# A change to a kernel

A Trainium2 kernel in raw Bass. Each change is traced through the code before it is run; then its result is given, and at the end why.

## The inputs

From the reference program:

~~~python
D_MODEL = 1024
BATCH = 1
SEQ = 256
DEPTH = 1
EPS = 1e-6
NEG = -1e30
A_HEADS = 8
A_KV_HEADS = 2
A_HEAD_DIM = 64
WINDOW = 128
BLOCK = 128
N_BUCKETS = 32
MAX_DISTANCE = 128
B_HEADS = 8
Q_LORA = 384
KV_LORA = 256
NOPE_DIM = 64
ROPE_DIM = 32
V_DIM = 64
ROPE_THETA = 10000.0
A_WIDTH = A_HEADS * A_HEAD_DIM
B_WIDTH = B_HEADS * V_DIM
MIX_WIDTH = A_WIDTH + B_WIDTH
IN_SPLITS = (A_WIDTH, A_KV_HEADS * A_HEAD_DIM, A_KV_HEADS * A_HEAD_DIM, Q_LORA, KV_LORA, ROPE_DIM)
IN_WIDTH = sum(IN_SPLITS)
N_EXPERTS = 16
EXPERT_FF = 1024
CAPACITY_FACTOR = 2
DEPTH_2 = 2
N_MIXERS = 2
S5_GROUP = 16
S5_GROUPS = D_MODEL // S5_GROUP
S5_STATE = 64
S5_CHUNK = 128
DT_MIN = 1e-3
DT_MAX = 1e-1
FOX_HEADS = 16
FOX_HEAD_DIM = D_MODEL // FOX_HEADS
Q_BLOCK = 128
FGATE_B_LO = 2.0
FGATE_B_HI = 6.0
D_FF = 2816
CONV_W = 3
N_S5 = (DEPTH_2 + 1) // 2
N_FOX = DEPTH_2 // 2
_drawn_inputs = setup_inputs
def setup_inputs(seed=0):
    out = dict(first_inputs(seed))
    for name, value in second_inputs(seed + 1).items():
        if name != "x":
            out[name + "_2"] = value
    return out
def setup_inputs(seed=0):
    import zlib
    import numpy as np
    out = dict(_drawn_inputs(seed))
    spreads = {}
    factors = {'a_sink': 8.0,
     'norm_g_2': 8.0,
     'ada_b_2': 5.599,
     's5_lam_re_2': 64.0,
     's5_lam_im_2': 64.0,
     's5_log_dt_2': 64.0,
     's5_b_re_2': 64.0,
     's5_b_im_2': 64.0,
     's5_c_re_2': 64.0,
     's5_c_im_2': 64.0,
     'ffn_conv_b_2': 8.0,
     'final_g_2': 32.78}
    for name, (base, spread) in spreads.items():
        noise = np.random.default_rng([zlib.crc32(name.encode()), seed]).standard_normal(out[name].shape)
        drawn = base * np.exp(spread * noise) if base else spread * noise
        out[name] = __import__('jax').numpy.asarray(drawn.astype(out[name].dtype))
    for name, factor in factors.items():
        out[name] = (out[name] * factor).astype(out[name].dtype)
    return out
~~~

## The kernel

This version passes the check below. Parts that the changes do not touch are left out, as marked.

~~~python
from contextlib import ExitStack
import concourse.bass as bass
import numpy as np
from concourse import mybir
F32 = mybir.dt.float32
I32 = mybir.dt.int32
F32R = mybir.dt.float32r
ALU = mybir.AluOpType
ACT = mybir.ActivationFunctionType
AX = mybir.AxisListType
ds = bass.ds
P = 128
D = 1024
T = 256
NT = T // P
NC = D // P
# ... lines 17 to 25 left out
BUCKETS, MAX_DISTANCE = 32, 128
# ... lines 27 to 31 left out
Z_W = Z_KR + ROPE
Z_COLS = [(0, 512), (512, 512), (1024, Z_W - 1024)]
LINE = 2 * T - 1
NE = 16
# ... lines 36 to 41 left out
DFF = 2816
NF = DFF // P
LAYERS = 4
SLOTS = 6
SLOT = 4096
ADA_STEPS = LAYERS * 6
COLS = {}
def _layout():
    at = 0
    for name, n in [("ln1", 8), ("ln2", 8), ("cq", 3), ("ckv", 2), ("outg", 8), ("norm", 32), ("s5d", 8),
                    ("convw", 2 * 3 * NF), ("convb", 2 * NF), ("adab", LAYERS * 24), ("c", 8), ("lre", PAIRS),
# ... lines 53 to 62 left out
def constants():
# ... lines 64 to 79 left out
    half = BUCKETS // 2
    exact = half // 2
    n = np.abs(rel)
    large = exact + np.floor(np.log(np.maximum(n, 1) / exact) / np.log(MAX_DISTANCE / exact) * (half - exact)
                             + 1e-6).astype(int)
    bucket = np.where(rel > 0, half, 0) + np.where(n < exact, n, np.minimum(large, half - 1))
# ... lines 86 to 95 left out
def weight_plan():
    order, slot_of, nth, before, high_slot = [], {}, {}, {}, {}
    uses, holds, at = [0] * SLOTS, [None] * SLOTS, 0
    def load(name, n=1, times=1, apart=False, to=None):
        nonlocal at
        at = at if to is None else to
        first = sum(k[0] == name for k in order)
        for i in range(first, first + n):
            order.append((name, i))
            slot_of[name, i], nth[name, i], before[name, i] = at, uses[at], [holds[at]]
            holds[at] = (name, i)
            uses[at] += times
            at = (at + 1) % SLOTS
            if apart:
                high_slot[name, i] = at
# ... lines 111 to 133 stand in the diff
    return order, slot_of, nth, before, high_slot
def released(name, i):
    if name == "w_in":
        return "z_mm", 2 * (i + 1)
    if name == "ada":
        return "ada_mm", i + 1
# ... lines 140 to 143 left out
    if name == "expert":
        return "expert_mm", SLOTS * (NE - 1) + i + 1
    if name == "s5":
        return ("u_mm", "glu_mm", "s5out_mm")[i // 2], 2 * (i % 2 + 1)
    if name == "fox":
        return ("fox_mm", 2 * (i + 1)) if i < 6 else ("foxout_mm", 2 * (i - 5))
# ... lines 150 to 156 stand in the diff
    order, slot_of, nth_of, before, high_slot = weight_plan()
    line_dram = nc.dram_tensor("bias_line", [AH, BANK], F32).ap()
    with ExitStack() as ctx:
        def sb(name, shape, dt=F32):
            return ctx.enter_context(nc.sbuf_tensor(name, shape, dt))
        sems = {}
        def S(name):
            if name not in sems:
                sems[name] = ctx.enter_context(nc.semaphore(name))
            return sems[name]
        ps = ctx.enter_context(nc.psum_tensor("ps", [P, 8, BANK], F32))
        with nc.sbuf_tensor("ring", [P, SLOTS, SLOT], F32) as ring:
            pass
        ringr = sb("ring_parts", [P, SLOTS, SLOT], F32R)
        X = sb("X", [P, NT, D])
        with nc.sbuf_tensor("XH", [P, 2 * NT * D], F32) as XH:
# ... lines 173 to 175 left out
        XNr = XHr[:, 0:NT * D].rearrange("p (c t) -> p c t", c=NC)
        HT = XH[:, NT * D:2 * NT * D].rearrange("p (c t) -> p c t", c=NC)
# ... lines 178 to 194 left out
        with nc.sbuf_tensor("W", [P, WN], F32) as W:
# ... lines 196 to 207 left out
        def C(name, i=0):
            a, n = COLS[name]
            assert i < n
            return pc[:, a + i:a + i + 1]
# ... lines 212 to 304 left out
        to = Bt_[:, 0:1024].rearrange("p (s k q j) -> p s k q j", s=2, k=2, q=4)
# ... lines 306 to 317 left out
        GB = adaS[:, :, :].rearrange("p b n -> p (b n)")
        apd = XNf[:, 0:516].rearrange("p (b t) -> p b t", b=2)
        cv = XNf[:, 516:516 + 2 * T].rearrange("p (b t) -> p b t", b=2)
        sl = XNf[:, 1028:1028 + 2 * T].rearrange("p (b t) -> p b t", b=2)
        fg = kc[:, CONST["mask"][0]:CONST["mask"][0] + D]
        def low_at(at):
# ... lines 324 to 330 stand in the diff
        GallR = SPLIT[:, 6 * D:6 * D + NT * BANK].rearrange("p (t n) -> p t n", t=NT)
        (GBx, fqT_, fkT_, fv_, nf_, ft_, PT2_) = carve(D, NC * T, NC * T, NT * D, FH * 384, 4 * T, 2 * BANK)
        fqT = fqT_.rearrange("p (c t) -> p c t", c=NC)
        fkT = fkT_.rearrange("p (c t) -> p c t", c=NC)
        fv = fv_.rearrange("p (t n) -> p t n", t=NT)
        nf = nf_.rearrange("p (h j) -> p h j", h=FH)
# ... lines 337 to 339 left out
        def filled_at(name, i, more=0):
            return more * 16 + 16 * (nth_of[name, i] + 1)
        APART = [("s5", i) for i in range(6)] + [("fox", i) for i in range(8)]
        def apart_high(act, n):
            name = APART[n]
            act.wait_ge(filled_sem[slot_of[name]], filled_at(*name))
            act.activation(ringr[:, high_slot[name], :], ring[:, slot_of[name], :], ACT.Copy
                           ).then_inc(S("w_high"), 1)
        def apart_low(eng, n, half):
            name = APART[n]
            a = slice(half * SLOT // 2, (half + 1) * SLOT // 2)
            eng.wait_ge(S("w_high"), n + 1)
# ... lines 352 to 357 stand in the diff
        FOX_U = [(0, 0), (0, 1), (1, 0), (1, 1)]
        def score(h, n):
            o = (h // 2 % 2) * T
            return ps[:, 2 * (h // 4) + h % 2, o:o + n]
        def half_unit(s):
            u = s // 2
            t, half = FOX_U[u - 4] if u >= 4 else (u % 2, u // 2)
            return u, t, half, P * (t + 1) if u >= 4 else T
        class Chain:
# ... lines 367 to 383 left out
            def wait(self, value):
                self.eng.wait_ge(self.sem, value)
# ... lines 386 to 393 left out
        def _(sp):
            for t in range(NT):
                sp.dma_start(X[:, t, :], x[0, t * P:(t + 1) * P, :]).then_inc(S(f"x{t}_loaded"), 16)
            def begin(name, i):
                for past in before[name, i]:
                    if past:
                        sem, value = released(*past)
                        sp.wait_ge(S(sem), value)
                return slot_of[name, i]
            def load(s, n, src):
                sp.dma_start(ring[:, s, 0:n], src).then_inc(filled_sem[s], 16)
# ... lines 405 to 407 left out
            def expert(e, first):
                for j in range(SLOTS):
                    if first:
                        s = begin("expert", j)
                    else:
                        s = slot_of["expert", j]
                        sp.wait_ge(S("expert_mm"), e * SLOTS + (j + 1 - SLOTS))
                    load(s, SLOT, block(expert_src[j // 2], e * 2 + j % 2))
            def ffn_tiles(k, i, first):
                for b in range(2):
                    for name, n, src, parts in ((f"up{k}", 2048, (up0, up1)[k], ("up_low",)),
                                                (f"down{k}", 1024, (dn0, dn1)[k], ("down_low",))):
                        if first:
                            s = begin(name, b)
                        else:
                            s = slot_of[name, b]
                            for part in parts:
                                sp.wait_ge(S(part), i * 2 + (NF * k + b - 1))
                        load(s, n, src[ds(i * 2 + b, 1)].rearrange("a p n -> p (a n)"))
# ... lines 427 to 434 stand in the diff
                    load(begin(name, i), (3 * 768, 2 * 1024)[i], (w_qb, w_kvb)[i])
                elif name == "w_o":
                    load(begin(name, i), SLOT, block(w_o, i))
                elif name == "expert" and i == 0:
                    expert(0, True)
                    with sp.Fori(1, NE) as e:
                        expert(e, False)
                elif name == "s5":
                    load(begin(name, i), SLOT, block((s5_in, s5_glu, s5_out)[i // 2], i % 2))
                elif name == "up0" and i == 0:
                    ffn_tiles(0, 0, True)
                    with sp.Fori(1, NF // 2) as i2:
                        ffn_tiles(0, i2, False)
                elif name == "fox":
                    load(begin(name, i), SLOT, block(fox_in, i) if i < 6 else block(fox_out, i - 6))
                elif name == "up1" and i == 0:
                    ffn_tiles(1, 0, True)
                    with sp.Fori(1, NF // 2) as i2:
                        ffn_tiles(1, i2, False)
            for t in range(NT):
                sp.wait_ge(S("final"), t + 1)
                sp.dma_start(out[0, t * P:(t + 1) * P, :], XN[:, t, :]).then_inc(S("out_written"), 16)
            sp.wait_ge(S("out_written"), 16 * NT)
        @block.tensor
        def _(pe):
            def filled(name, i, more=0):
                s = slot_of[name, i]
                pe.wait_ge(filled_sem[s], filled_at(name, i, more))
                return ring[:, s, :]
            def mm(o, l, r, a, z_, **kw):
                return pe.matmul(o, l, r, start=a, stop=z_, skip_group_check=True, **kw)
# ... lines 466 to 482 left out
            def ht_ready(k):
                pe.wait_ge(S("ht_act"), k + 1)
                pe.wait_ge(S("ht_dve"), k + 1)
            def first_ready(k):
                pe.wait_ge(S("ht_act"), k + 1)
                pe.wait_ge(S("ht_low0"), SPLIT_TURNS.index(k) + 1)
            def second_ready(k):
                pe.wait_ge(S("ht_dve"), k + 1)
            def ada_product(n, w):
                w = w.rearrange("p (c n) -> p c n", c=NC)
                for c in range(NC):
                    j = c % 4
                    last = mm(ps[32 * j:32 * j + 32, 7, :], silc[:, c:c + 1].to_broadcast([P, 32]), w[:, c, :],
                              c < 4, c >= 4, tile_position=(0, 32 * j))
                last.then_inc(S("ada_mm"), 1)
            def ada_turn(n, b, bank):
                pe.wait_ge(S("ada_copied"), n + 1)
                for k in range(4):
                    last = mm(ps[:, bank, k:k + 1], adaS[:, b, k * P:k * P + P], K("sel1"), True, True)
                last.then_inc(S("ada_turned"), 1)
            def ada_first(n):
                w = filled("ada", n)
# ... lines 505 to 509 left out
            def parts(name, i):
                if name == "w_o":
                    pe.wait_ge(S("wo_low"), i + 1)
                else:
                    for half in range(2):
                        pe.wait_ge(S(f"w_low{half}"), APART.index((name, i)) + 1)
                return [ringr[:, s, :].rearrange("p (c n) -> p c n", c=NC) for s in (high_slot[name, i],
                                                                                     slot_of[name, i])]
            def rows_by_parts(name, i, lh, ll, banks, sem, turned=None):
                wh, wl = parts(name, i)
                for t in range(NT):
                    for c in range(NC):
                        if turned is not None and t == 0 and c == NC // 2:
                            second_ready(turned)
                        for j, (l, w) in enumerate(((lh, wh), (ll, wh), (lh, wl))):
                            last = mm(ps[:, banks[t], :], l[:, c, t * P:t * P + P], w[:, c, :], c + j == 0,
                                      c == NC - 1 and j == 2)
                    last.then_inc(S(sem), 1)
            def features(name, i, rh, rl, banks, sem, second_half=None, turned=None):
                wh, wl = parts(name, i)
                for f in range(4):
                    for c in range(NC):
                        if second_half and f == 0 and c == 4:
                            pe.wait_ge(S(second_half), 2)
                        if turned is not None and f == 0 and c == 4:
                            second_ready(turned)
                        for j, (w, h) in enumerate(((wh, rh), (wl, rh), (wh, rl))):
                            last = mm(ps[:, banks[f // 2], (f % 2) * T:(f % 2) * T + T],
                                      w[:, c, f * P:f * P + P], h[:, c, :], c + j == 0, c == NC - 1 and j == 2)
                    if f % 2:
                        last.then_inc(S(sem), 1)
            def gate_rows(layer, banks):
                for c in range(NC):
                    last = mm(ps[:, banks[c // 4], (c % 4) * P:(c % 4) * P + P],
                              mod[:, layer, 16 + c:17 + c].to_broadcast([P, P]), ident, True, True)
# ... lines 545 to 556 stand in the diff
                    mm(ps[0:AH, 6, 0:LINE], rb[:, :], K("onehot", BUCKETS + 1), True, True
                       ).then_inc(S("line_mm"), 1)
            ada_first(0)
            pe.wait_ge(S("z_copied"), 6)
            pe.wait_ge(S("line_copied"), 1)
            pe.wait_ge(S("za_normed"), 1)
# ... lines 563 to 587 left out
            wq = filled("qkvb", 0)[:, 0:3 * 768].rearrange("p (c n) -> p c n", c=3)
            for t in range(NT):
                for n in range(2):
                    for c in range(3):
                        last = mm(ps[:, 2 * t + n, 0:384], cT[:, c, t * P:t * P + P],
# ... lines 593 to 595 left out
            wk = filled("qkvb", 1)[:, 0:2 * 1024].rearrange("p (c n) -> p c n", c=2)
            pe.wait_ge(S("ka_copied"), 1)
            for t in range(NT):
                for n in range(2):
                    if t == 1 and n == 1:
                        pe.wait_ge(S("qkv_copied"), 1)
                    for c in range(2):
                        last = mm(ps[:, (4, 5, 6, 0)[2 * t + n], :], cT[:, 3 + c, t * P:t * P + P],
# ... lines 604 to 621 left out
            def scores(s):
                u, t, half, n = half_unit(s)
                for h in range(4 * (s % 2), 4 * (s % 2) + 4):
                    o = score(h, n)
                    if u < 2:
                        mm(o, qTa[0:AD, h, t * P:t * P + P], kTa[0:AD, h // 4, :], True, False)
                        last = mm(o, K("anti"), Lb[:, h, P * (1 - t):P * (1 - t) + T], False, True)
                    elif u < 4:
                        last = mm(o, qTb[0:BQ, h, t * P:t * P + P], kTb[0:BQ, h, :], True, True)
                    else:
                        f, r = (8 * half + h) // 2, h % 2
                        last = mm(o, fqT[64 * r:64 * r + 64, f, t * P:t * P + P],
# ... lines 634 to 646 left out
            def outputs(g):
                u, t, half, n = half_unit(g // 2)
# ... lines 649 to 652 left out
                for hh in range(2):
                    h = 2 * (g % 4) + hh
                    for kb in range(n // P):
# ... lines 656 to 659 left out
                        else:
                            a = 512 * half + 64 * h
                            v = fv[:, kb, a:a + 64]
                        o = (2 * hh + kb) * P
                        last = mm(ps[:, 6, 64 * h:64 * h + 64], pt[:, g % 2, o:o + P], v, kb == 0,
# ... lines 665 to 693 left out
            first_ready(1)
            for i in range(2):
                rows_by_parts("w_o", i, XNr, wol, ((4, 5), (6, 0))[i], "wo_mm", turned=None if i else 1)
# ... lines 697 to 701 left out
            ht_ready(2)
            for t in range(NT):
                for c in range(NC):
                    last = mm(ps[:, 4, t * NE:t * NE + NE], HT[:, c, t * P:t * P + P], wr[:, c, :], c == 0, c == 7)
# ... lines 706 to 717 left out
            for c in range(NC):
                if c == 7:
                    pe.wait_ge(S("xe_copied"), 1)
                for t in range(NT):
                    for part in (xgh, xgl):
                        last = mm(ps[:, c % 7, :], part[:, t * D + c * P:t * D + c * P + P], GallR[:, t, :],
# ... lines 724 to 726 left out
            pe.wait_ge(S("ada_kept"), ADA_FIRST)
            def expert(i, b):
                def at(per, add):
                    return i * (2 * per) + (b * per + add)
                def grouped(j, lhs, bank, first):
                    w = filled("expert", j, i * 2 + b).rearrange("p (c n) -> p c n", c=4)
                    for n in range(2):
                        for c in range(4):
                            last = mm(ps[32 * c:32 * c + 32, bank + n, :], lhs[:, c, :],
# ... lines 736 to 746 left out
                for s_, (src, sem) in enumerate(((Gs, "g_copied"), (Us, "u_copied"))):
# ... lines 748 to 785 left out
            def bu(ct):
# ... lines 787 to 789 left out
                for k in range(2):
                    for n in range(SL):
                        for q in range(4):
                            r = slice(32 * q, 32 * q + 32)
                            last = mm(ps[:, q, k * TJ:k * TJ + TJ], Bst[r, ct % 2, k, n, :],
                                      uP[r, ct, SL - 1 - n, :], n == 0, n == SL - 1, tile_position=(32 * q, 0))
                last.then_inc(S("bu_mm"), 1)
            def near(ct):
# ... lines 798 to 800 left out
                for n in range(SL):
                    w = (SL - n) * TJ
                    mm(ps[:, 4 + ct % 2, n * TJ:T], Kx[:, ct % 2, n, :], uT[:, ct, 0:w], n == 0, False)
            def far(ct):
                pe.wait_ge(S("st_ready"), 2 * ct + 2)
                pe.wait_ge(S("rot_out"), ct + 1)
                for n in range(SL):
                    for k in range(2):
                        for q in range(4):
                            last = mm(ps[32 * q:32 * q + 32, 4 + ct % 2, n * TJ:n * TJ + TJ],
# ... lines 811 to 813 left out
            def ada_step(k):
                if k:
                    ada_turn(ADA_FIRST + k - 1, (k - 1) % 2, 6)
                if k < ADA_STEPS - ADA_FIRST:
                    ada_product(ADA_FIRST + k, filled("ada", ADA_FIRST + k))
# ... lines 819 to 833 left out
            for i in range(2):
                features("s5", 2 + i, XNr, yl, (2 * i, 2 * i + 1), "glu_mm", None if i else "y_low")
            pe.wait_ge(S("y2_ready"), 4)
            pe.wait_ge(S("gate_copied"), 1)
            for i in range(2):
                rows_by_parts("s5", 4 + i, y2h, y2l, (4 + 2 * i, 5 + 2 * i), "s5out_mm")
            def ffn(k, turned):
                turn(turned)
                for b in range(4, 8):
                    mm(ps[:, b, :], zb[0:1, 0:P], zb[0:1, :], True, False)
                def up(i, b, first=False):
                    pe.wait_ge(S("up_low"), i * 2 + (NF * k + b + 1))
                    for a in range(2):
                        for c in range(NC):
                            if first and a == 0 and c == NC // 2:
                                second_ready(turned)
                            for j, (w, h) in enumerate(((uh, HTh), (ul, HTh), (uh, HTl))):
                                last = mm(ps[:, b, a * T:a * T + T], w[:, b, a, c * P:c * P + P], h[:, c, :],
                                          c + j == 0, c == NC - 1 and j == 2)
                    last.then_inc(S("up_mm"), 1)
                def down(i, b, closing=False):
                    pe.wait_ge(S("down_low"), i * 2 + (NF * k + b + 1))
                    pe.wait_ge(S("g_ready"), i * 2 + (NF * k + b + 1))
                    for n in range(2):
                        for t in range(NT):
                            for g, w in ((gh, dh), (gl, dh), (gh, dl)):
                                last = mm(ps[:, 4 + 2 * n + t, :], g[:, b, t * P:t * P + P],
# ... lines 861 to 866 left out
                def closed(b):
                    mm(ps[:, b, :], zb[0:1, 0:P], zb[0:1, :], False, True).then_inc(S("ffn_mm"), 1)
                first_ready(turned)
                up(0, 0, True)
                gate_rows(2 * k + 1, (2, 3))
                with pe.Fori(0, NF // 2 - 1) as i:
# ... lines 873 to 876 left out
                up(NF // 2 - 1, 1)
                down(NF // 2 - 1, 0)
                down(NF // 2 - 1, 1, True)
            ffn(0, 4)
            turn(5)
            first_ready(5)
            for i in range(2):
                features("fox", i, XNr, foxl, (2 * i, 2 * i + 1), "fox_mm", turned=None if i else 5)
            for i in range(2):
                features("fox", 2 + i, XNr, foxl, (4 + 2 * i, 5 + 2 * i), "fox_mm")
            pe.wait_ge(S("fk_copied"), 1)
            for c in range(NC):
                last = mm(ps[0:FH, 4, 0:T], wf[:, c, :], HT[:, c, :], c == 0, c == NC - 1)
            last.then_inc(S("f_mm"), 1)
            pe.wait_ge(S("fq_copied"), 4)
            for i in range(2):
                rows_by_parts("fox", 4 + i, XNr, foxl, (2 * i, 2 * i + 1), "fox_mm")
# ... lines 894 to 899 left out
            for j in range(FH // 2):
                if j >= 2:
                    pe.wait_ge(S("nf_ready"), j - 1)
                for h in range(2):
                    last = mm(ps[:, 6 + j % 2, h * T:h * T + T],
# ... lines 905 to 913 left out
            first_ready(6)
# ... lines 915 to 918 left out
        def _(act):
# ... lines 920 to 928 left out
            def root(k, before, value, scaled=True):
# ... lines 930 to 935 left out
                if scaled:
                    act.wait_ge(S("rs_ready"), k + 1)
                    for half, done in ((0, "xn_first1"), (1, "xn_normed1")):
                        a = slice(half * BANK, half * BANK + BANK)
                        act.activation(XN[:, 1, a], X[:, 1, a], ACT.Copy, scale=rs[:, 1:2]).then_inc(S(done), 1)
            def features_in(k, scale, bias, split=None):
                for c in range(4):
                    act.wait_ge(S("xn_turned"), 4 * k + c // 2 + 1)
                    last = act.activation(HT[:, c, :], ps[:, c // 2, (c % 2) * T:(c % 2) * T + T],
                                          ACT.Identity if bias else ACT.Copy,
                                          **({"bias": bias(c)} if bias else {}), scale=scale(c) if scale else 1.0)
                if split:
                    own(last)
                    act.wait_ge(S("xn_turned"), 4 * k + 4)
                    last = act.activation(split[0][:, 0:4, :], HT[:, 0:4, :], ACT.Copy)
                last.then_inc(S("ht_act"), 1)
                if split:
                    act.wait_ge(S("ht_wide"), SPLIT_TURNS.index(k) + 1)
                    act.activation(split[0][:, 4:8, :], HT[:, 4:8, :], ACT.Copy).then_inc(S("ht_high"), 1)
            def ada_copy(n, b):
                act.wait_ge(S("ada_mm"), n + 1)
                act.activation(adaS[:, b, :], ps[:, 7, :], ACT.Copy).then_inc(S("ada_copied"), 1)
            def ada_keep(n, dst, bank):
                act.wait_ge(S("ada_turned"), n + 1)
                act.activation(dst, ps[:, bank, 0:4], ACT.Copy).then_inc(S("ada_kept"), 1)
            def ada_keep_first(n):
                ada_keep(n, modraw[:, n // 6, 4 * (n % 6):4 * (n % 6) + 4], 7)
            def exponentials(s):
                u, t, half, n = half_unit(s)
# ... lines 965 to 969 left out
                    src = score(h, n) if u < 4 else Pex[:, h, 0:n]
                    act.activation(Pex[:, h, 0:n], src, ACT.Exp, bias=ngm[:, u, h:h + 1], scale=scale,
                                   accum_out=den[:, u, h:h + 1]).then_inc(S("exp_done"), 1)
                if u < 2 and s % 2:
                    act.activation(snk[:, u, :], snk[:, u, :], ACT.Exp).then_inc(S("sink_exp"), 1)
# ... lines 975 to 982 stand in the diff
                    act.activation(rs13[:, :, 0:10], ss13[:, :, 0:10], ACT.Sqrt).then_inc(S("z_std"), 1)
                for t in range(NT):
                    act.wait_ge(S("z_mm"), 2 * n + t + 1)
                    act.activation(z[:, t, a:a + w], ps[:, 2 * n + t, 0:w], ACT.Copy).then_inc(S("z_copied"), 1)
                if n == 0:
                    act.wait_ge(S("line_mm"), 1)
                    act.activation(lineS[:, 0:LINE], ps[0:AH, 6, 0:LINE], ACT.Copy).then_inc(S("line_copied"), 1)
# ... lines 990 to 997 left out
            for g in range(4):
                act.wait_ge(S("qa_turned"), g + 1)
                t, h = g // 2, 4 * (g % 2)
                act.activation(qTa[0:AD, h:h + 4, t * P:t * P + P],
                               ps[0:AD, g, :].rearrange("p (h t) -> p h t", h=4), ACT.Copy,
                               scale=C("aq")[0:AD]).then_inc(S("qa_copied"), 1)
            ada_keep_first(0)
            for j in range(5):
                act.wait_ge(S("c_turned"), j // 2 + 1)
                act.activation(cT[:, j, :], ps[:, (5, 6, 0)[j // 2], (j % 2) * T:(j % 2) * T + T], ACT.Copy,
                               scale=C("cq", j) if j < 3 else C("ckv", j - 3)).then_inc(S("c_copied"), 1)
            ada_copy(1, 1)
            for g in range(8):
# ... lines 1011 to 1015 left out
                if g < 4:
                    act.activation(qb[:, t, 384 * n:384 * n + 384], ps[:, g, 0:384],
                                   ACT.Copy).then_inc(S("qkv_copied"), 1)
                else:
                    act.activation(kv[:, t, BANK * n:BANK * n + BANK], ps[:, (4, 5, 6, 0)[g - 4], :],
                                   ACT.Copy).then_inc(S("qkv_copied"), 1)
# ... lines 1022 to 1025 left out
            for g in range(4):
                act.wait_ge(S("qb_turned"), g + 1)
                t, h = g // 2, 4 * (g % 2)
                act.activation(qTb[0:BQ, h:h + 4, t * P:t * P + P],
                               ps[0:BQ, g, :].rearrange("p (h t) -> p h t", h=4), ACT.Copy,
                               scale=C("qbg")[0:BQ]).then_inc(S("qb_copied"), 1)
# ... lines 1032 to 1049 left out
            features_in(1, lambda c: C("outg", c), None, (XNr, wol))
# ... lines 1051 to 1058 left out
            act.wait_ge(S("ada_kept"), ADA_FIRST)
            act.dma_start(adaS[:, :, :].rearrange("p k n -> p (k n)"), braw).then_inc(S("b_loaded"), 16)
            features_in(2, lambda c: C("ln2", c), None)
            act.wait_ge(S("xn_turned"), 12)
            act.activation(xgh, XNf, ACT.Copy).then_inc(S("rows_high"), 1)
# ... lines 1064 to 1068 left out
            for c in range(NC):
                act.wait_ge(S("xe_mm"), c + 1)
                act.activation(xeA[:, c, :], ps[:, c % 7, :], ACT.Copy, scale=C("ln2", c)
                               ).then_inc(S("xe_copied"), 1)
            def expert(i, b):
# ... lines 1074 to 1076 left out
                act.activation(Gs.rearrange("p (b n) -> p b n", b=2), ps[:, 0:2, :],
                               ACT.Copy).then_inc(S("g_copied"), 1)
                act.wait_ge(S("sct_mm"), at(1, 1))
                act.activation(ScT[:, :], ps[:, 7, 0:T], ACT.Copy).then_inc(S("sct_copied"), 1)
# ... lines 1081 to 1083 left out
                act.activation(Ys[:, 0:BANK], ps[:, 5, :], ACT.Copy).then_inc(S("y0_copied"), 1)
                if b:
                    act.wait_ge(S("table_mm"), i + 1)
                    act.activation(Bt_[:, ds(i * BANK, BANK)], ps[:, 7, :], ACT.Copy
# ... lines 1088 to 1091 left out
            def cst(ct):
                if ct >= 2:
                    act.wait_ge(S("cy_mm"), ct - 1)
                for g in range(2):
                    h = slice(64 * g, 64 * g + 64)
                    last = act.activation(Cst[h, ct % 2, :, :, 16 * g:16 * g + 16].rearrange("p q m c -> p (q m) c"),
                                          O[h, 4 * ct:4 * ct + 4, :, :, :].rearrange("p q k n c -> p (q k n) c"),
                                          ACT.Copy)
                last.then_inc(S("st_ready"), 1)
            def bst(ct):
                if ct >= 2:
                    act.wait_ge(S("bu_mm"), ct - 1)
                for g in range(2):
                    last = act.activation(Bst[:, ct % 2, :, :, 64 * g:64 * g + 64].rearrange("p k n s -> p (k n) s"),
                                          Bt[:, ct, :, :], ACT.Copy, scale=K("mask2")[:, g:g + 1])
# ... lines 1107 to 1110 left out
            features_in(3, lambda c: gsc[:, 0, c:c + 1], lambda c: mod[:, 0, c:c + 1], (XNr, s5l))
# ... lines 1112 to 1116 left out
            for j in range(4):
                act.wait_ge(S("u_mm"), j + 1)
                for c in range(2):
                    last = act.activation(uP[:, 2 * j + c, :, :],
                                          ps[:, 4 + j, c * T:c * T + T].rearrange("p (j i) -> p i j", i=SL), ACT.Copy)
                last.then_inc(S("u_copied5"), 1)
            def ada_step(k):
                if k:
                    ada_keep(ADA_FIRST + k - 1, modraw[:, 2 + (k - 1) // 6, 4 * ((k - 1) % 6):4 * ((k - 1) % 6) + 4], 6)
                if k < ADA_STEPS - ADA_FIRST:
                    ada_copy(ADA_FIRST + k, k % 2)
            for ct in range(NC):
# ... lines 1129 to 1135 left out
                act.activation(HT[:, ct, :].rearrange("p (j i) -> p i j", i=SL),
# ... lines 1137 to 1140 left out
                if ct == 4:
                    act.activation(XNr[:, 0:4, :], HT[:, 0:4, :], ACT.Copy).then_inc(S("y_high"), 1)
# ... lines 1143 to 1145 left out
            act.activation(XNr[:, 4:8, :], HT[:, 4:8, :], ACT.Copy).then_inc(S("y_high"), 1)
            apart_high(act, 4)
            act.wait_ge(S("gate_mm"), 1)
            act.activation(GBs.rearrange("p (b n) -> p b n", b=2), ps[:, 6:8, :], ACT.Copy
# ... lines 1150 to 1156 left out
            def ffn(k, turned, layer, roots):
                def up_high(i, b, first=False):
                    name = f"up{k}"
                    act.wait_ge(filled_sem[slot_of[name, b]], filled_at(name, b, i))
                    if not first:
                        act.wait_ge(S("up_mm"), i * 2 + (NF * k + b - 1))
                    act.activation(uh[:, b], ring[:, slot_of[name, b], 0:2048].rearrange("p (a n) -> p a n", a=2),
                                   ACT.Copy).then_inc(S("up_high"), 1)
                def down_high(i, b, first=False):
                    name = f"down{k}"
                    act.wait_ge(filled_sem[slot_of[name, b]], filled_at(name, b, i))
                    if not first:
                        act.wait_ge(S("down_mm"), i * 2 + (NF * k + b - 1))
                    act.activation(dh[:, b, :], ring[:, slot_of[name, b], 0:D], ACT.Copy
# ... lines 1171 to 1173 left out
                features_in(turned, lambda c: gsc[:, layer, c:c + 1], lambda c: mod[:, layer, c:c + 1],
# ... lines 1175 to 1178 left out
                act.activation(GB.rearrange("p (b n) -> p b n", b=2), ps[:, 2:4, :], ACT.Copy
                               ).then_inc(S("gate_copied"), 1)
                def tiles(i, ups, first=False):
                    for b in range(2):
                        act.wait_ge(S("up_mm"), i * 2 + (NF * k + b + 1))
                        act.activation(apd[:, b, 2:2 + T], ps[:, b, 0:T], ACT.Copy).then_inc(S("a_copied"), 1)
                        act.wait_ge(S("conv_done"), i * 2 + (NF * k + b + 1))
# ... lines 1186 to 1193 left out
                with act.Fori(1, NF // 2 - 1) as i:
                    tiles(i, True)
                tiles(NF // 2 - 1, False)
# ... lines 1197 to 1199 left out
            features_in(5, lambda c: gsc[:, 2, c:c + 1], lambda c: mod[:, 2, c:c + 1], (XNr, foxl))
            apart_high(act, 7)
            for j in range(4):
                act.wait_ge(S("fox_mm"), j + 1)
                act.activation(fqT[:, 2 * j:2 * j + 2, :], ps[:, j, :].rearrange("p (c t) -> p c t", c=2),
                               ACT.Copy, scale=float(FD) ** -0.5).then_inc(S("fq_copied"), 1)
# ... lines 1206 to 1212 left out
            for j in range(4):
                act.wait_ge(S("fox_mm"), 9 + j)
                n, t = j // 2, j % 2
                act.activation(fv[:, t, BANK * n:BANK * n + BANK], ps[:, j, :], ACT.Copy
# ... lines 1217 to 1222 left out
            act.activation(GBx.rearrange("p (b n) -> p b n", b=2), ps[:, 0:2, :], ACT.Copy
                           ).then_inc(S("gate_copied"), 1)
            features_in(6, None, None, (oh, foxl))
            act.wait_ge(S("scores_mm"), 16)
            act.dma_start(fg, final_g.partition_broadcast(P)).then_inc(S("fg_loaded"), 16)
            ffn(1, 7, 3, 5)
            root(6, "x_gated", 4, False)
        @block.gpsimd
# ... lines 1231 to 1236 stand in the diff
                own(pool.tensor_copy(ringr[:, high, :], ring[:, raw, :]))
                tt(ringr[:, raw, :], ring[:, raw, :], ringr[:, high, :].bitcast(F32), ALU.subtract
                   ).then_inc(S("wo_low"), 1)
            pool.wait_ge(S("s5a"), 2)
            def pairs(x):
                return x.rearrange("p (a q) -> p a q", q=4).unsqueeze(3)
            def squared(fc, fs, nc_, ns_):
# ... lines 1244 to 1246 left out
                own(tt(b, a, b, ALU.subtract))
# ... lines 1248 to 1251 left out
            def doubled(m):
                bc, bs = (pairs(tk[:, k, :]).to_broadcast([P, NC, 4, m]) for k in (10, 11))
                lo, hi = slice(0, m), slice(m, 2 * m)
# ... lines 1255 to 1257 left out
                own(tt(Ec[:, :, :, hi], Ec[:, :, :, hi], t1, ALU.subtract))
# ... lines 1259 to 1269 left out
            tt(xgl, XNf, xgh.bitcast(F32), ALU.subtract).then_inc(S("rows_low"), 1)
# ... lines 1271 to 1280 left out
            for n in range(2, 5):
# ... lines 1282 to 1285 left out
                own(tt(PW[:, 0, n, :], a, b, ALU.subtract))
# ... lines 1287 to 1294 left out
            def table(ct):
                r = slice(4 * ct, 4 * ct + 4)
                def power(x, n):
                    return x[:, 0:n, r].unsqueeze(3).to_broadcast([P, n, 4, S5C])
                def raw(k):
# ... lines 1300 to 1303 left out
                tt(t1, raw(0), power(PW[:, 0], SL), ALU.mult)
                own(tt(t2, raw(1), power(PW[:, 1], SL), ALU.mult))
                own(tt(Bc[:, 0], t1, t2, ALU.subtract))
                tt(t1, raw(0), power(PW[:, 1], SL), ALU.mult)
                own(tt(t2, raw(1), power(PW[:, 0], SL), ALU.mult))
# ... lines 1309 to 1317 left out
                own(tt(ow[:, 0], t1, t2, ALU.subtract))
                tt(t1, out(0), power(NP, 5), ALU.mult)
                own(tt(t2, out(1), power(PW[:, 0], 5), ALU.mult))
                own(tt(ow[:, 1], t1, t2, ALU.subtract))
# ... lines 1322 to 1352 left out
            for ct in range(NC):
                decay(ct)
                kx(ct)
                if ct >= 6:
                    for half in range(2):
                        apart_low(pool, ct - 4, half)
# ... lines 1359 to 1364 left out
            for n in (12, 13):
                for half in range(2):
                    apart_low(pool, n, half)
        @block.vector
        def _(v):
# ... lines 1370 to 1380 left out
            def normed(k):
                for half, done in ((0, "xn_first"), (1, "xn_normed")):
                    a = slice(half * BANK, half * BANK + BANK)
                    ts(XN[:, 0, a], X[:, 0, a], rs[:, 0:1], None, ALU.mult).then_inc(S(done), 1)
            def features_in(k, scale, bias, split=None):
                for c in range(4, 8):
                    v.wait_ge(S("xn_turned"), 4 * k + c // 2 + 1)
                    src = ps[:, c // 2, (c % 2) * T:(c % 2) * T + T]
                    if scale is None:
                        last = v.tensor_copy(HT[:, c, :], src)
                    elif bias is None:
                        last = ts(HT[:, c, :], src, scale(c), None, ALU.mult)
                    else:
                        last = ts(HT[:, c, :], src, scale(c), bias(c), ALU.mult, ALU.add)
                if split:
                    last.then_inc(S("ht_wide"), 1)
                    high, low = split
# ... lines 1398 to 1403 stand in the diff
            def bcast(col, shape):
                return col.unsqueeze(2).to_broadcast(shape)
            v.wait_ge(S("x0_loaded"), 16)
# ... lines 1407 to 1413 stand in the diff
                a, w = Z_COLS[n]
                for t in range(NT):
                    v.wait_ge(S("z_copied"), 2 * n + t + 1)
                    last = tt(zsq[:, t, a:a + w], z[:, t, a:a + w], z[:, t, a:a + w], ALU.mult)
                own(last)
                for t in range(NT):
# ... lines 1420 to 1433 left out
            for t in range(NT):
                for k, (a, b) in enumerate(((Z_CQ, Z_CKV), (Z_CKV, Z_KR), (Z_KR, Z_W))):
# ... lines 1436 to 1448 left out
            def rotate(t, o1, o2, x1, x2, heads):
# ... lines 1450 to 1456 left out
                tt(o1, r[:, 0], r[:, 1], ALU.subtract)
# ... lines 1458 to 1463 left out
            for t in range(NT):
                last = ts(kTa[0:AD, :, t * P:t * P + P],
                          ps[0:AD, 4, 2 * P * t:2 * P * t + 2 * P].rearrange("p (g t) -> p g t", g=2),
                          C("ak")[0:AD], float(AD) ** -0.5, ALU.mult, ALU.mult)
# ... lines 1468 to 1504 left out
            for g in range(4):
                v.wait_ge(S("kb_turned"), g + 1)
                t, h = g // 2, 4 * (g % 2)
                ts(kTb[0:BQ, h:h + 4, t * P:t * P + P],
                   ps[0:BQ, (4 + g) % 7, :].rearrange("p (h t) -> p h t", h=4), C("kbg")[0:BQ], None, ALU.mult
                   ).then_inc(S("kb_copied"), 1)
            def maxima(s):
                u, t, half, n = half_unit(s)
                h0 = 4 * (s % 2)
                v.wait_ge(S("scores_mm"), s + 1)
                if u >= 4:
                    v.wait_ge(S("pt_turned"), 2 * s - 2)
                    for h in range(h0, h0 + 4):
                        hh = 8 * half + h
# ... lines 1519 to 1527 left out
                if u < 2:
                    sink = R("sink")[:, h0:h0 + 4]
                    own(tt(m, m, sink, ALU.max))
                    tt(snk[:, u, h0:h0 + 4], sink, m, ALU.subtract)
# ... lines 1532 to 1545 left out
            def normalized(u):
                _, t, half, _ = half_unit(2 * u)
# ... lines 1548 to 1553 left out
                tt(XN[:, t, BANK * half:BANK * half + BANK].rearrange("p (h d) -> p h d", h=8),
# ... lines 1555 to 1569 left out
            for half in range(2):
                for t in range(NT):
                    o = XN[:, t, BANK * half:BANK * half + BANK]
                    own(v.tensor_tensor_reduce(sq, o, o, 1.0, 0.0, ALU.mult, ALU.add, ss[:, t:t + 1]))
                if half == 0:
# ... lines 1575 to 1580 left out
            for half in range(2):
                for t in range(NT):
                    o = XN[:, t, BANK * half:BANK * half + BANK]
                    last = ts(o, o, ss13[:, 0, 2 * half + t:2 * half + t + 1], None, ALU.mult)
                last.then_inc(S(("xn_first", "xn_normed")[half]), 1)
            features_in(1, lambda c: C("outg", c), None, (XNr, wol))
            def exponential(dst, src):
                n, r, p, bits = tk[:, 7, :], tk[:, 8, :], tk[:, 9, :], tk[:, 10, :]
                own(ts(n, src, float(1 / np.log(2)), MAGIC, ALU.mult, ALU.add))
                own(ts(n, n, MAGIC, None, ALU.subtract))
# ... lines 1591 to 1659 left out
            work, mask, ones_, cum, _, pos = (aft[0:NE, i, :] for i in range(6))
# ... lines 1661 to 1741 left out
            def y_low(j):
                v.wait_ge(S("y_high"), j + 1)
                a = slice(4 * j, 4 * j + 4)
                tt(yl[:, a, :], HT[:, a, :], XNr[:, a, :].bitcast(F32), ALU.subtract).then_inc(S("y_low"), 1)
            rotate_in(0)
            ready = driven(0)
            for ct in range(NC):
                b = ct % 2
                own.wait(ready)
# ... lines 1751 to 1756 left out
                own.wait(scanned)
# ... lines 1758 to 1765 left out
                own.wait(back)
# ... lines 1767 to 1769 left out
                tt(xst[:, b, :, 1, 1:TJ + 1], to[:, 0, 1], to[:, 1, 0], ALU.add).then_inc(S("rot_out"), 1)
# ... lines 1771 to 1787 left out
            def ffn(k, turned, layer, roots):
                norm(roots)
                normed(turned)
                def up_low(i, b):
                    v.wait_ge(S("up_high"), i * 2 + (NF * k + b + 1))
                    tt(ul[:, b, :, :], ring[:, slot_of[f"up{k}", b], 0:2 * D].rearrange("p (a n) -> p a n", a=2),
                       uh[:, b, :, :].bitcast(F32), ALU.subtract).then_inc(S("up_low"), 1)
                def down_low(i, b):
                    v.wait_ge(S("down_high"), i * 2 + (NF * k + b + 1))
                    tt(dl[:, b, :], ring[:, slot_of[f"down{k}", b], 0:D], dh[:, b, :].bitcast(F32),
                       ALU.subtract).then_inc(S("down_low"), 1)
# ... lines 1799 to 1805 left out
                def tiles(i, ups):
                    for b in range(2):
                        def w(j):
                            return pc[:, ds(i * 2 + (cw + (3 * k + j) * NF + b), 1)]
                        v.wait_ge(S("a_copied"), i * 2 + (NF * k + b + 1))
# ... lines 1811 to 1815 left out
                        v.wait_ge(S("conv_silu"), i * 2 + (NF * k + b + 1))
# ... lines 1817 to 1937 left out
~~~

## The check

Each version is built for the chip and then run in the instruction-level simulator with its race detector on. The run must end, and the outputs must be finite and agree with the reference within bounds. A version can fail by a data race, a semaphore race, a deadlock, NaN or inf, wrong values, a read of memory that it has not written, or a refusal by the build. The simulator fills memory that was never written with NaN and refuses most reads of bytes that still belong to an earlier tile.

## Change 1, to the kernel above

~~~diff
--- before.py
+++ after.py
@@ -111,23 +111,22 @@
                 before[name, i].append(holds[at])
                 holds[at] = (name, i)
                 at = (at + 1) % SLOTS
-    load("w_in", 3)
-    load("ada", 1)
+    load("w_in", 3, apart=True)
     load("qkvb", 2)
-    load("ada", ADA_FIRST - 2)
+    load("ada", ADA_FIRST - 1)
     load("w_o", 2, apart=True)
     load("ada", 1)
     load("expert", SLOTS, NE)
     load("s5", 2, apart=True)
-    load("ada", 8, to=4)
-    load("s5", 1, apart=True, to=0)
-    load("ada", 2, to=2)
-    load("s5", 1, apart=True, to=4)
-    load("ada", 2, to=2)
-    load("s5", 1, apart=True, to=2)
-    load("s5", 1, apart=True, to=0)
-    load("up0", 2, NF // 2, to=4)
-    load("down0", 2, NF // 2, to=2)
+    load("ada", 8, to=1)
+    load("s5", 1, apart=True, to=3)
+    load("ada", 2, to=5)
+    load("s5", 1, apart=True, to=1)
+    load("ada", 2, to=5)
+    load("s5", 1, apart=True, to=5)
+    load("s5", 1, apart=True, to=3)
+    load("up0", 2, NF // 2, to=1)
+    load("down0", 2, NF // 2, to=5)
     load("fox", 8, apart=True)
     load("up1", 2, NF // 2)
     load("down1", 2, NF // 2)
@@ -150,7 +149,7 @@
     k = int(name[-1])
     return name[:-1] + "_mm", NF * k + NF - 1 + i
 ADA_FIRST = 12
-SPLIT_TURNS = (1, 3, 4, 5, 6, 7)
+SPLIT_TURNS = (0, 1, 3, 4, 5, 6, 7)
 ADA_AT = [((2 * c,), (2 * c + 1,)) for c in range(6)] + [((12,), ()), ((), ())]
 def build(nc, x, cons, cols, rows, relb, wrt, wff, bf16z, w_in, w_qb, w_kvb, w_o, w_gate, w_up, w_down, ada_w,
           s5_in, s5_glu, s5_out, braw, craw, fox_in, fox_out, up0, dn0, up1, dn1, final_g, out):
@@ -324,7 +323,7 @@
             return split_part(at, NC * T, "p (c t) -> p c t", c=NC)
         s5l, yl, y2h, y2l = low_at(S5_LOW), low_at(5 * D), low_at(0), low_at(2 * D)
         foxl = low_at(D + 3 * NC * T)
-        wol = low_at(0)
+        hl, wol = low_at(17216), low_at(0)
         oh = low_at(D)
         xgh = SPLIT[:, 2 * D:2 * D + NT * D]
         xgl = SPLIT[:, 4 * D:4 * D + NT * D]
@@ -352,6 +351,21 @@
             eng.tensor_tensor(ringr[:, slot_of[name], a], ring[:, slot_of[name], a],
                               ringr[:, high_slot[name], a].bitcast(F32), ALU.subtract
                               ).then_inc(S(f"w_low{half}"), 1)
+        def w_in_part(i, half):
+            raw, high, w = slot_of["w_in", i], high_slot["w_in", i], Z_COLS[i][1]
+            a = slice(half * NC * w // 2, (half + 1) * NC * w // 2)
+            return ring[:, raw, a], ringr[:, raw, a], ringr[:, high, a]
+        def w_in_high(copy, i, half, wait):
+            if half == 0:
+                wait(S("w_in_first"), 16 * (i + 1))
+            else:
+                wait(filled_sem[slot_of["w_in", i]], filled_at("w_in", i))
+            raw, _, high = w_in_part(i, half)
+            copy(high, raw).then_inc(S("w_in_high"), 1)
+        def w_in_low(v, i, half):
+            v.wait_ge(S("w_in_high"), 2 * i + half + 1)
+            raw, low, high = w_in_part(i, half)
+            v.tensor_tensor(low, raw, high.bitcast(F32), ALU.subtract).then_inc(S("w_in_low"), 1)
         filled_sem = [S(f"slot{i}_filled") for i in range(SLOTS)]
         N_PARAMS = 6
         IDENT = CONST["ident"][1]
@@ -427,8 +441,10 @@
             for name, i in order:
                 if name == "w_in":
                     a, n = Z_COLS[i]
-                    s = begin(name, i)
-                    load(s, NC * n, w_in[:, NC * a:NC * a + NC * n])
+                    s, half = begin(name, i), NC * n // 2
+                    sp.dma_start(ring[:, s, 0:half], w_in[:, NC * a:NC * a + half]).then_inc(S("w_in_first"), 16)
+                    sp.dma_start(ring[:, s, half:2 * half], w_in[:, NC * a + half:NC * a + 2 * half]
+                                 ).then_inc(filled_sem[s], 16)
                 elif name == "ada":
                     load(begin(name, i), SLOT, block(ada_w, i))
                 elif name == "qkvb":
@@ -545,12 +561,19 @@
                 last.then_inc(S("gate_mm"), 1)
             pe.wait_ge(S("ident_loaded"), 16)
             turn(0)
-            ht_ready(0)
+            first_ready(0)
             for n, (_, w) in enumerate(Z_COLS):
-                wz = filled("w_in", n)[:, 0:NC * w].rearrange("p (c n) -> p c n", c=NC)
+                wh, wl = (ringr[:, x_, 0:NC * w].rearrange("p (c n) -> p c n", c=NC)
+                          for x_ in (high_slot["w_in", n], slot_of["w_in", n]))
                 for t in range(NT):
                     for c in range(NC):
-                        last = mm(ps[:, 2 * n + t, 0:w], HT[:, c, t * P:t * P + P], wz[:, c, 0:w], c == 0, c == 7)
+                        if t == 0 and c % 4 == 0:
+                            pe.wait_ge(S("w_in_low"), 2 * n + c // 4 + 1)
+                            if n == 0 and c:
+                                second_ready(0)
+                        for j, (l, w_) in enumerate(((XNr, wh), (hl, wh), (XNr, wl))):
+                            last = mm(ps[:, 2 * n + t, 0:w], l[:, c, t * P:t * P + P], w_[:, c, 0:w], c + j == 0,
+                                      c == 7 and j == 2)
                     last.then_inc(S("z_mm"), 1)
                 if n == 0:
                     pe.wait_ge(S("params"), 16 * N_PARAMS)
@@ -975,8 +998,11 @@
             act.wait_ge(S("ident_loaded"), 16)
             root(0, "x1_loaded", 16)
             act.wait_ge(S("cols_loaded"), 16)
-            features_in(0, lambda c: C("ln1", c), None)
+            features_in(0, lambda c: C("ln1", c), None, (XNr, hl))
             act.activation(silc[:, :], CC("c"), ACT.Silu).then_inc(S("silu_c"), 1)
+            for n in (1, 2):
+                for half in range(2):
+                    w_in_high(lambda o, i: act.activation(o, i, ACT.Copy), n, half, act.wait_ge)
             for n, (a, w) in enumerate(Z_COLS):
                 if n == 2:
                     act.wait_ge(S("z_var"), 1)
@@ -1231,6 +1257,8 @@
         def _(pool):
             own = Chain(pool, "pool_own")
             tt = pool.tensor_tensor
+            for half in range(2):
+                w_in_high(pool.tensor_copy, 0, half, pool.wait_ge)
             for i in range(2):
                 raw, high = slot_of["w_o", i], high_slot["w_o", i]
                 pool.wait_ge(filled_sem[raw], filled_at("w_o", i))
@@ -1398,6 +1426,8 @@
                     v.wait_ge(S("ht_act"), k + 1)
                     tt(low[:, 0:4, :], HT[:, 0:4, :], high[:, 0:4, :].bitcast(F32), ALU.subtract
                        ).then_inc(S("ht_low0"), 1)
+                    if k == 0:
+                        w_in_low(v, 0, 0)
                     v.wait_ge(S("ht_high"), SPLIT_TURNS.index(k) + 1)
                     last = tt(low[:, 4:8, :], HT[:, 4:8, :], high[:, 4:8, :].bitcast(F32), ALU.subtract)
                 last.then_inc(S("ht_dve"), 1)
@@ -1407,7 +1437,11 @@
             norm(0)
             normed(0)
             v.wait_ge(S("cols_loaded"), 16)
-            features_in(0, lambda c: C("ln1", c), None)
+            features_in(0, lambda c: C("ln1", c), None, (XNr, hl))
+            for n in range(3):
+                for half in range(2):
+                    if n + half:
+                        w_in_low(v, n, half)
             v.wait_ge(S("params"), 16 * N_PARAMS)
             zsq = W[:, 9024:9024 + NT * Z_W].rearrange("p (t n) -> p t n", t=NT)
             def squares(n, heads):
~~~

### Trace

1. Hunks in order.
 - `weight_plan`: `w_in` becomes `apart=True`; `qkvb` moves ahead of the first `ada`; the explicit `to=` targets change. Touches the ring slots and `before`.
 - `SPLIT_TURNS` gains 0.
 - `hl = low_at(17216)`, a new SPLIT region of NC*T = 2048 columns.
 - New helpers `w_in_part`, `w_in_high`, `w_in_low`, with semaphores `w_in_first`, `w_in_high`, `w_in_low`.
 - SP: each `w_in` tile becomes two DMAs, the first on `w_in_first`, the second on the slot's semaphore.
 - PE: `first_ready(0)`, then three-product matmuls into banks `2 * n + t`.
 - ACT: `features_in(0)` splits into `XNr`; ACT makes the high parts of tiles 1 and 2.
 - Pool: makes the high parts of tile 0.
 - DVE: low parts, with tile 0 half 0 inside `features_in`, the other five after it.

2. Slots. `w_in` 0, 1, 2 take raw/high 0/1, 2/3, 4/5, and `at` returns to 0. `qkvb` takes 0, 1. `ada` 0..10 takes 2,3,4,5,0,1,2,3,4,5,0. `w_o` takes 1/2 and 3/4, `ada` 11 takes 5, and the experts take 0..5. Formerly `w_o` had 4/5 and 0/1, `ada` 11 had 2, and the experts began at 3. Everything from `w_o` on is therefore shifted by 3 modulo 6. `s5` now takes 0/1 and 2/3 instead of 3/4 and 5/0. The targets 4, 0, 2, 4, 2, 0, 4, 2 become 1, 3, 5, 1, 5, 3, 1, 5, the same shift. The count of `ada` is 11 + 1 + 8 + 2 + 2 = 24 = ADA_STEPS. The plan is consistent.

3. Does the new load order deadlock? `qkvb` 0 and 1 in slots 0 and 1 wait for `released("w_in", 0)`, which is `z_mm` >= 2. `ada` 0 and 1 wait for `z_mm` >= 4; `ada` 2 and 3 wait for 6. PE reaches `ada_first(0)` after all six z increments, so `ada` 0 can arrive. `ada` 4 now waits for `qkvb` 0, where `ada` 5 did before. That would matter only if PE took `ada` 4 before `qkvb` 0. The ACT stream has `ada_copy(1, 1)` directly before the qkv copies; the PE lines between are left out. Nothing printed shows a cycle.

4. The split of turn 0. ACT writes `HT[:, 0:4]`, chains, waits `xn_turned` >= 4, then copies into `XNr[:, 0:4]`. That copy may overwrite rows that the transposes read, but at 4 all transposes are done. The second copy waits `ht_wide` >= 1, which DVE raises after its own chunks 4 to 7. `SPLIT_TURNS.index(0)` is 0 and the later indices shift by one in both incrementer and waiter, so `ht_low0`, `ht_wide` and `ht_high` stay in step.

5. PSUM at the start of z. PE writes bank 0 after `first_ready(0)`: `ht_act` >= 1 follows ACT's reads of banks 0 and 1, and `ht_low0` >= 1 is raised by a DVE instruction that waits on `ht_act` and follows DVE's reads of banks 2 and 3. `second_ready(0)` stands before c = 4 of the first tile, where `XNr[:, 4:8]` and `hl[:, 4:8]` are first read: `ht_dve` >= 1 comes from the low subtraction, which waited for `ht_high`. One bank holds one start/stop group: c + j == 0 only at c = 0, j = 0, and the stop is at c = 7, j = 2. These reads close.

6. Operands. The copies and subtractions use SBUF only, so Pool is allowed. The half width is NC * w / 2: 2048 for w = 512, and 1664 for w = 416 (Z_W = 1440). Both fit in 4096. Column c of the weight view lies in half `c // 4`, matching the PE wait `2 * n + c // 4 + 1`. `w_in_low` itself is raised only by DVE in the order (0,0), (0,1), (1,0) and so on, so that wait is sound. Whether `hl` at 17216 overlaps another live region cannot be settled: the layout of SPLIT is left out.

7. The new DMA semaphore. SP runs for i = 0, 1, 2:
 `sp.dma_start(ring[:, s, 0:half], ...).then_inc(S("w_in_first"), 16)`.
 `before["w_in", i]` holds only None, for raw and for high, so `begin` waits for nothing. All three first-half DMAs can be in flight together on one semaphore. Pool waits `wait(S("w_in_first"), 16 * (i + 1))`, which is 16 for tile 0; ACT waits 32 and 48.
 Can 16 be met by increments other than tile 0's? The Trainium skill's DMA page says each participating SDMA engine adds its share as it finishes, that completion is not FIFO per issuing engine, and that two in-flight DMAs sharing a semaphore let a wait pass early. For example, 15 increments of tile 0 and 1 of tile 1 make 16 while one engine's data for tile 0 is missing. Nothing orders the DMAs: no wait on SP stands between them. This suspicion does not close. The kernel elsewhere gives each such load its own semaphore (`x{t}_loaded`, `slot{i}_filled`), or waits for the total (`params` at 16 * N_PARAMS).

8. The semaphore `w_in_high`. It is raised by Pool twice (tile 0, halves 0 and 1) and by ACT four times (tiles 1 and 2), through the same line `copy(high, raw).then_inc(S("w_in_high"), 1)`. DVE waits `v.wait_ge(S("w_in_high"), 2 * i + half + 1)`: 1, 2, 3, 4, 5, 6.
 Is ACT's first increment ordered behind Pool's two? ACT reaches it after `features_in(0)` and the Silu. That path waits for `xn_turned`, for `ht_wide`, and for `w_in_first` >= 32. None of these depends on Pool's copies. `ht_wide` is raised before DVE enters `w_in_low(v, 0, 0)`, so it gives no order either.
 The value 1 awaited for (0,0) can thus be supplied by ACT's copy of tile 1 half 0 while Pool is still copying tile 0. DVE would then read `ringr[:, 1, 0:2048]` unfinished and overwrite raw slot 0, which Pool still reads. Value 2 for (0,1) has the same weakness, and value 3 for (1,0) needs both engines. Only 6 is unambiguous. On a likely schedule Pool finishes first, so values may well be right, but the wait can be met by different increments.

9. Remaining places. `w_in_high(..., half 1)` waits on the slot's own semaphore at 16, one DMA only, so it closes. For `w_in` at slots 0, 2, 4 the per-slot counts are one DMA each (`uses` rises by 1), so the later `filled_at` values agree. The release of the high slots by `z_mm` covers the last PE reads of both parts.

10. Weighing. Two new semaphores lack an order between increments and waits. `w_in_first` is met first, on Pool's opening wait, with three DMAs outstanding. `w_in_high` repeats the fault across Pool and ACT, and would stand even if DMAs of one queue were taken as ordered. The data race of step 8 is a consequence of these waits. The forecast is that the detector reports a semaphore race; a pass would need it to accept both.

Verdict before the run: it fails with a semaphore race (chance of passing: 6 in 100).

### Result

The version failed with a semaphore race.

~~~text
SemaphoreRace: Pool (I-5027) waits for semaphore $108 w_in_first >= 16, which can be met by SP (I-54) (incremented it to 16) and also by SP (I-58) (incremented it to 48): on hardware the wait may pass after either.
~~~

## Trying a fix

Step 7 found this: Pool (I-5027) waits for $108 `w_in_first` >= 16, which SP's I-54 or I-58 can meet. Each first half needs its own count; its high slot's semaphore supplies one. For step 8's slip on `w_in_high`, a semaphore per raising engine is used.

~~~diff
--- before.py
+++ after.py
@@ -110,4 +110,5 @@
                 high_slot[name, i] = at
                 before[name, i].append(holds[at])
+                uses[at] += name == "w_in"
                 holds[at] = (name, i)
                 at = (at + 1) % SLOTS
@@ -358,11 +359,11 @@
         def w_in_high(copy, i, half, wait):
             if half == 0:
-                wait(S("w_in_first"), 16 * (i + 1))
+                wait(filled_sem[high_slot["w_in", i]], 16)
             else:
                 wait(filled_sem[slot_of["w_in", i]], filled_at("w_in", i))
             raw, _, high = w_in_part(i, half)
-            copy(high, raw).then_inc(S("w_in_high"), 1)
+            copy(high, raw).then_inc(S(f"w_in_high{min(i, 1)}"), 1)
         def w_in_low(v, i, half):
-            v.wait_ge(S("w_in_high"), 2 * i + half + 1)
+            v.wait_ge(S(f"w_in_high{min(i, 1)}"), 2 * max(i - 1, 0) + half + 1)
             raw, low, high = w_in_part(i, half)
             v.tensor_tensor(low, raw, high.bitcast(F32), ALU.subtract).then_inc(S("w_in_low"), 1)
@@ -443,5 +444,6 @@
                     a, n = Z_COLS[i]
                     s, half = begin(name, i), NC * n // 2
-                    sp.dma_start(ring[:, s, 0:half], w_in[:, NC * a:NC * a + half]).then_inc(S("w_in_first"), 16)
+                    sp.dma_start(ring[:, s, 0:half], w_in[:, NC * a:NC * a + half]
+                                 ).then_inc(filled_sem[high_slot[name, i]], 16)
                     sp.dma_start(ring[:, s, half:2 * half], w_in[:, NC * a + half:NC * a + 2 * half]
                                  ).then_inc(filled_sem[s], 16)
~~~

The first halves raise the semaphores of slots 1, 3 and 5, whose next loads wait for `z_mm`, after the high copies; `uses` lifts later targets by 16. `w_in_high0` is raised by Pool alone, `w_in_high1` by ACT alone. One name goes and one comes, so the semaphore total stays. The risks are a left-out count that ignores `nth`, and an overlap of `hl` that the first fault hid. A pass is likelier than not. Chance of passing: 78 in 100.

The patched version passed the check.

The pass bears out the cure for `w_in_first`: each first half counts on a semaphore with no other load in flight, and the split into halves is kept. It adds no wait and gives up no overlap. The patched version was not run on a chip. "One name goes and one comes" is loose: two names go and two come. The split of `w_in_high` was not tested alone.

## Why change 1 failed

The rule is from the Trainium skill's DMA page: DMAs in flight together on one semaphore finish engine by engine, so 16 does not prove that tile 0 landed. A chip can be harmed (not run): Pool may copy stale bytes of tile 0. In the kernel before the change each `w_in` tile was one load on its own slot's semaphore.

The trace in hindsight. Step 7 decided it, by the right cause. Step 2 is false in "4, 0, 2, 4, 2, 0, 4, 2 become 1, 3, 5, 1, 5, 3, 1, 5": there are nine targets, 4, 0, 2, 4, 2, 2, 0, 4, 2, which become 1, 3, 5, 1, 5, 5, 3, 1, 5; the shift by 3 still holds. Step 8 is false in "value 3 for (1,0) needs both engines": ACT makes four increments and could reach 3 alone. Its main finding, that ACT can supply values 1 and 2, stands by the code, though the message reports only `w_in_first`. Steps 3 and 6 left the PE order and the SPLIT layout open on left-out lines; the pass of the patched version shows no fault there in the simulator.

To carry over. When a load is split into several DMAs that count on one new semaphore, check for each wait below the total whether a later DMA, issued without a wait between, can fill the count. When two engines increment one semaphore, check for each wait on an intermediate value that every increment it does not count is ordered after the wait, or after the increments that it counts.
